# A change to a kernel

A Trainium2 kernel in Tile. Each change is traced through the code before it is run; then its result is given, and at the end why.

## The reference

~~~python
import jax, jax.numpy as jnp
from jax import lax
import numpy as np
D_MODEL = 2048
BATCH = 1
SEQ = 512
DEPTH = 1
CHUNK = 64
PLE_DIM = 256
EPS = 1e-6
ATT_HEAD_DIM = 64
ATT_WIDTH = D_MODEL // 2
ATT_HEADS = ATT_WIDTH // ATT_HEAD_DIM
BAND_CHUNKS = 9
MAX_REL_DIST = 256
GLA_HEADS = 4
GLA_WIDTH = D_MODEL // 2
GLA_DV = GLA_WIDTH // GLA_HEADS
GLA_KEY_WIDTH = GLA_WIDTH // 2
GLA_DK = GLA_KEY_WIDTH // GLA_HEADS
GLA_GATE_RANK = 16
GLA_GATE_TAU = 16.0
MIX_WIDTH = ATT_WIDTH + GLA_WIDTH
IN_SPLITS = (ATT_WIDTH, ATT_WIDTH, ATT_WIDTH,
             GLA_KEY_WIDTH, GLA_KEY_WIDTH,
             GLA_WIDTH, GLA_WIDTH,
             GLA_GATE_RANK)
IN_PROJ_WIDTH = sum(IN_SPLITS)
D_FF = 5632
CONV_WIDTH = 3
kernel_name = "hybrid_chunked_attn_gla_convffn_ple"
def rms_norm(x, w):
    xf = x.astype(jnp.float32)
    y = xf * lax.rsqrt(jnp.mean(xf * xf, axis=-1, keepdims=True) + EPS)
    return (y * w.astype(jnp.float32)).astype(x.dtype)
def split_cols(t, sizes):
    idx = [int(v) for v in np.cumsum(sizes)[:-1]]
    return jnp.split(t, idx, axis=-1)
def rel_pos_bias(table):
    q_idx = jnp.arange(CHUNK) + (BAND_CHUNKS - 1) * CHUNK
    k_idx = jnp.arange(BAND_CHUNKS * CHUNK)
    dist = jnp.clip(q_idx[:, None] - k_idx[None, :], -MAX_REL_DIST, MAX_REL_DIST) + MAX_REL_DIST
    return table[:, dist]
def chunked_band_attention(q, k, v, bias_table):
    B, T, H, hd = q.shape
    nc = T // CHUNK
    pad = (BAND_CHUNKS - 1) * CHUNK
    band = BAND_CHUNKS * CHUNK
    k_pad = jnp.pad(k, ((0, 0), (pad, 0), (0, 0), (0, 0)))
    v_pad = jnp.pad(v, ((0, 0), (pad, 0), (0, 0), (0, 0)))
    bias = rel_pos_bias(bias_table).astype(jnp.float32)[None]
    key_off = jnp.arange(band) - pad
    q_chunks = q.reshape(B, nc, CHUNK, H, hd).transpose(1, 0, 2, 3, 4)
    scale = hd ** -0.5
    neg = jnp.finfo(jnp.float32).min
    def one_chunk(args):
        c, qc = args
        start = c * CHUNK
        kb = lax.dynamic_slice_in_dim(k_pad, start, band, axis=1)
        vb = lax.dynamic_slice_in_dim(v_pad, start, band, axis=1)
        s = jnp.einsum('bqhd,bkhd->bhqk', qc, kb).astype(jnp.float32) * scale + bias
        valid = (start + key_off) >= 0
        s = jnp.where(valid[None, None, None, :], s, neg)
        pr = jax.nn.softmax(s, axis=-1).astype(vb.dtype)
        return jnp.einsum('bhqk,bkhd->bqhd', pr, vb)
    out = lax.map(one_chunk, (jnp.arange(nc), q_chunks))
    return out.transpose(1, 0, 2, 3, 4).reshape(B, T, H * hd)
def gated_linear_attention(q, k, v, log_a):
    B, T, H, dk = q.shape
    dv = v.shape[-1]
    nc = T // CHUNK
    def to_chunks(t):
        return t.reshape(B, nc, CHUNK, H, t.shape[-1]).transpose(0, 1, 3, 2, 4).astype(jnp.float32)
    qc = to_chunks(q) * (dk ** -0.5)
    kc = to_chunks(k)
    vc = to_chunks(v)
    b = jnp.cumsum(to_chunks(log_a), axis=3)
    b_last = b[:, :, :, -1:, :]
    q_dec = qc * jnp.exp(b)
    k_inv = kc * jnp.exp(-b)
    k_to_end = kc * jnp.exp(b_last - b)
    causal = jnp.tril(jnp.ones((CHUNK, CHUNK), dtype=bool))
    attn = jnp.where(causal, jnp.einsum('bnhid,bnhjd->bnhij', q_dec, k_inv), 0.0)
    o_intra = jnp.einsum('bnhij,bnhjv->bnhiv', attn, vc)
    chunk_update = jnp.einsum('bnhjd,bnhjv->bnhdv', k_to_end, vc)
    chunk_decay = jnp.exp(b_last[:, :, :, 0, :])
    def step(S, xs):
        upd, dec = xs
        return dec[..., None] * S + upd, S
    S0 = jnp.zeros((B, H, dk, dv), jnp.float32)
    _, S_prev = lax.scan(step, S0, (chunk_update.transpose(1, 0, 2, 3, 4),
                                    chunk_decay.transpose(1, 0, 2, 3)))
    S_prev = S_prev.transpose(1, 0, 2, 3, 4)
    o_inter = jnp.einsum('bnhid,bnhdv->bnhiv', q_dec, S_prev)
    o = o_intra + o_inter
    return o.transpose(0, 1, 3, 2, 4).reshape(B, T, H, dv)
def causal_depthwise_conv(u, w, bias):
    T = u.shape[1]
    up = jnp.pad(u, ((0, 0), (CONV_WIDTH - 1, 0), (0, 0)))
    y = bias
    for tap in range(CONV_WIDTH):
        y = y + up[:, tap:tap + T] * w[tap]
    return y
def setup_inputs(seed: int = 0) -> dict:
    key = jax.random.key(seed)
    ks = jax.random.split(key, 20)
    f32 = jnp.float32
    def nrm(k, shape, scale):
        return jax.random.normal(k, shape, f32) * scale
    def gain(k, shape):
        return 1.0 + 0.05 * jax.random.normal(k, shape, f32)
    return {
        "x": nrm(ks[0], (BATCH, SEQ, D_MODEL), 1.0),
        "p": nrm(ks[1], (DEPTH, BATCH, SEQ, PLE_DIM), 1.0),
        "norm_mix_w": gain(ks[2], (DEPTH, D_MODEL)),
        "w_in": nrm(ks[3], (DEPTH, D_MODEL, IN_PROJ_WIDTH), D_MODEL ** -0.5),
        "att_rel_bias": nrm(ks[4], (DEPTH, ATT_HEADS, 2 * MAX_REL_DIST + 1), 0.3),
        "w_gla_gate_up": nrm(ks[5], (DEPTH, GLA_GATE_RANK, GLA_KEY_WIDTH), GLA_GATE_RANK ** -0.5),
        "b_gla_gate": nrm(ks[6], (DEPTH, GLA_KEY_WIDTH), 0.5),
        "gla_norm_w": gain(ks[7], (DEPTH, GLA_DV)),
        "w_out": nrm(ks[8], (DEPTH, MIX_WIDTH, D_MODEL), MIX_WIDTH ** -0.5),
        "norm_ffn_w": gain(ks[9], (DEPTH, D_MODEL)),
        "w_ffn_up": nrm(ks[10], (DEPTH, D_MODEL, 2 * D_FF), D_MODEL ** -0.5),
        "w_ffn_conv": nrm(ks[11], (DEPTH, CONV_WIDTH, 2 * D_FF), CONV_WIDTH ** -0.5),
        "b_ffn_conv": nrm(ks[12], (DEPTH, 2 * D_FF), 0.02),
        "w_ffn_down": nrm(ks[13], (DEPTH, D_FF, D_MODEL), D_FF ** -0.5),
        "norm_ple_w": gain(ks[14], (DEPTH, D_MODEL)),
        "w_ple_gate": nrm(ks[15], (DEPTH, D_MODEL, D_MODEL), D_MODEL ** -0.5),
        "w_ple_proj": nrm(ks[16], (DEPTH, PLE_DIM, D_MODEL), PLE_DIM ** -0.5),
        "final_norm_w": gain(ks[17], (D_MODEL,)),
    }
def reference(x, p, norm_mix_w, w_in, att_rel_bias, w_gla_gate_up, b_gla_gate, gla_norm_w,
              w_out, norm_ffn_w, w_ffn_up, w_ffn_conv, b_ffn_conv, w_ffn_down,
              norm_ple_w, w_ple_gate, w_ple_proj, final_norm_w):
    B, T, _ = x.shape
    for i in range(DEPTH):
        h = rms_norm(x, norm_mix_w[i])
        proj = h @ w_in[i]
        q_a, k_a, v_a, q_g, k_g, v_g, r_g, gate_lr = split_cols(proj, IN_SPLITS)
        hs_a = (B, T, ATT_HEADS, ATT_HEAD_DIM)
        y_a = chunked_band_attention(q_a.reshape(hs_a), k_a.reshape(hs_a), v_a.reshape(hs_a),
                                     att_rel_bias[i])
        gate_logit = (gate_lr @ w_gla_gate_up[i] + b_gla_gate[i]).astype(jnp.float32)
        log_a = (jax.nn.log_sigmoid(gate_logit) / GLA_GATE_TAU).reshape(B, T, GLA_HEADS, GLA_DK)
        o_g = gated_linear_attention(q_g.reshape(B, T, GLA_HEADS, GLA_DK),
                                     k_g.reshape(B, T, GLA_HEADS, GLA_DK),
                                     v_g.reshape(B, T, GLA_HEADS, GLA_DV), log_a)
        o_g = rms_norm(o_g.astype(x.dtype), gla_norm_w[i]).reshape(B, T, GLA_WIDTH)
        y_g = o_g * jax.nn.silu(r_g)
        x = x + jnp.concatenate([y_a, y_g], axis=-1) @ w_out[i]
        h = rms_norm(x, norm_ffn_w[i])
        u = causal_depthwise_conv(h @ w_ffn_up[i], w_ffn_conv[i], b_ffn_conv[i])
        u_gate, u_val = jnp.split(u, 2, axis=-1)
        x = x + (jax.nn.gelu(u_gate) * u_val) @ w_ffn_down[i]
        h = rms_norm(x, norm_ple_w[i])
        g = jax.nn.sigmoid(h @ w_ple_gate[i])
        x = x + g * (p[i] @ w_ple_proj[i])
    return rms_norm(x, final_norm_w)
_drawn_inputs = setup_inputs
def setup_inputs(seed=0):
    import zlib
    import numpy as np
    out = dict(_drawn_inputs(seed))
    spreads = {}
    factors = {'gla_norm_w': 2.707, 'b_ffn_conv': 4.21, 'norm_ple_w': 21.289, 'att_rel_bias': 3.219}
    for name, (base, spread) in spreads.items():
        noise = np.random.default_rng([zlib.crc32(name.encode()), seed]).standard_normal(out[name].shape)
        drawn = base * np.exp(spread * noise) if base else spread * noise
        out[name] = __import__('jax').numpy.asarray(drawn.astype(out[name].dtype))
    for name, factor in factors.items():
        out[name] = (out[name] * factor).astype(out[name].dtype)
    return out
~~~

## The kernel

This version passes the check below. Parts that the changes do not touch are left out, as marked.

~~~python
from contextlib import ExitStack
import concourse.bass as bass
import concourse.tile as tile
from concourse import mybir
from concourse.masks import make_identity
from concourse._compat import with_exitstack
F32 = mybir.dt.float32
F32R = mybir.dt.float32r
I32 = mybir.dt.int32
AF = mybir.ActivationFunctionType
ALU = mybir.AluOpType
P = 128
T = 512
D = 2048
KD = D // P
CHUNK = 64
NCH = T // CHUNK
TT = T // P
EPS = 1e-6
DFF = 5632
FB = DFF // P
# ... lines 22 to 24 left out
OPS = ("R11", "R21", "R22", "N1", "T3", "N2", "T4")
PRODUCTS = {"P1": ("L11", "R11", "A"), "P2": ("L12", "R21", "B"), "P6": ("S2", "N2", "A"), "P5": ("S1", "N1", "C"),
            "P7": ("S3", "T3", "A"), "P3": ("S4", "R22", "C"), "P4": ("L22", "T4", "A")}
PLAIN = ("P1", "P2", "P6", "P5", "P7", "P3", "P4")
HALVES = ("P1", "P2", "P6", "P7", "P4", "P5", "P3")
# ... lines 30 to 34 left out
def encoder_block(ctx: ExitStack, tc: tile.TileContext, A, out):
    nc = tc.nc
    PSUM = bass.MemoryType.PSUM
    cp = ctx.enter_context(tc.tile_pool(name="const", bufs=1))
    tp = ctx.enter_context(tc.tile_pool(name="tmp", bufs=2))
    pg = ctx.enter_context(tc.tile_pool(name="pages", bufs=1))
    dp = ctx.enter_context(tc.tile_pool(name="dram", bufs=1, space=bass.MemoryType.DRAM))
    hctx = ExitStack()
    hp = hctx.enter_context(tc.tile_pool(name="h", bufs=1))
# ... lines 44 to 49 stand in the diff
    nc.gpsimd.memset(ones, 1.0)
    epst = cp.tile([P, 1], F32, name="epst")
    nc.gpsimd.memset(epst, EPS)
    warm = cp.tile([P, 1], F32, name="warm")
    nc.scalar.activation(warm, ones[:, 0:1], AF.Copy)
    pw = pa.tile([P, T], F32, tag="aux", name="pw")
    for _ in range(11):
        nc.tensor.matmul(pw[:, :P], ones, ones, start=True, stop=True)
    acc = cp.tile([P, T], F32, name="acc")
    rb = cp.tile([P, T], F32, name="rb")
    rtok = cp.tile([P, TT], F32, name="rtok")
    cw = cp.tile([P, 2 * FB, 4], F32, name="cw")
    counts = {}
    def page(ring, name, dt=F32, shape=(P, 1024)):
        tags = RINGS[ring]
        i = counts.get(ring, 0)
        counts[ring] = i + 1
        tag = tags[i % len(tags)]
        return page_pool(tag).tile(list(shape), dt, tag=tag, name=name)
# ... lines 69 to 76 left out
    def wtile(src, name, parts=1, between=None):
        n = src.shape[1]
        raw = page("wr", name + "_r")
        hi, lo = page("wh", name + "_h", F32R), page("wl", name + "_l", F32R)
# ... lines 81 to 93 left out
    def proj(po, srcs, acts, name, order=None):
        nk = len(acts)
        order = list(order or range(nk))
        per = 8
        tiles = {}
        for i, kt in enumerate(order):
            h = kt // per
            if h not in tiles:
                tiles[h] = srcs[h] if isinstance(srcs[h], tuple) else wtile(srcs[h], f"{name}_{h}")
            hi, lo = tiles[h]
            o = (kt % per) * P
            mm3(po, hi[:, o:o + P], lo[:, o:o + P], acts[kt], i == 0, i == nk - 1)
    def split(dst, src):
        nc.scalar.activation(dst[:, 0, :], src, AF.Copy)
        nc.vector.tensor_tensor(dst[:, 1, :], src, dst[:, 0, :].bitcast(F32), ALU.subtract)
    def split_scaled(dst, src, col):
        nc.scalar.activation(dst[:, 0, :], src, AF.Copy, scale=col)
# ... lines 111 to 121 stand in the diff
        for t in range(nt):
            for i, sumsq in enumerate(parts):
                nc.tensor.matmul(ms[:, t:t + 1], sumsq[:, t * P:(t + 1) * P], ones[:, 0:1],
                                 start=i == 0, stop=i == len(parts) - 1)
        w = tp.tile([P, 3 * TT], F32, tag="tok", name="tok")
        a, y, t = w[:, 0:nt], w[:, TT:TT + nt], w[:, 2 * TT:2 * TT + nt]
        nc.vector.tensor_scalar(a, ms[:, 0:nt], 1.0 / n, EPS, ALU.mult, ALU.add)
        nc.scalar.activation(y, a, AF.Sqrt)
        nc.vector.reciprocal(y, y)
        nc.vector.tensor_tensor(t, y, y, ALU.mult)
        nc.vector.scalar_tensor_tensor(t, t, -0.5, a, ALU.mult, ALU.mult)
        nc.vector.scalar_tensor_tensor(dst, t, 1.5, y, ALU.add, ALU.mult)
    def rstd_bc(rt):
        nt = rt.shape[1]
        dg = tp.tile([P, T], F32, tag="dg", name="dg", bufs=1)
        for t in range(nt):
            nc.vector.tensor_scalar(dg[:, t * P:(t + 1) * P], ident, rt[:, t:t + 1], None, ALU.mult)
        pb = psum_aux("pb")[:, :nt * P]
        nc.tensor.matmul(pb, ones, dg[:, :nt * P], start=True, stop=True)
        return pb
# ... lines 142 to 156 stand in the diff
    def xslot(i, name):
        return pairs[i % 8][:, i // 8, :]
    cols = cp.tile([P, 4 * KD + 6], F32, name="cols")
    nmix, nffn, nple, nfin = (cols[:, i * KD:(i + 1) * KD] for i in range(4))
    bgate = cols[:, 4 * KD:4 * KD + 4]
    gnw = cols[:, 4 * KD + 4:4 * KD + 6]
    h1 = []
    def load_input(kt):
        if kt == 0:
            nc.sync.dma_start(cols, A["cols"])
        xt = xslot(kt, f"x0_{kt}")
        nc.sync.dma_start(xt, A["x"][kt])
        h = slot(kt, f"h1_{kt}")
        split_scaled(h, xt, nmix[:, kt:kt + 1])
        h1.append(h)
        return xt
    def vproj(src, V, start=False):
        for c in range(2):
            ps = [psum_mm(f"v{c}_{t}") for t in range(TT)]
            for kp in range(KD // 2):
                first = start and c == 0
                xs = []
                if first and kp > 0:
                    xs.append(load_input(2 * kp))
                hi, lo = wtile(src[c, kp], f"wv{c}_{kp}", 2 if first and kp < 2 else 1,
# ... lines 182 to 206 left out
        r = tp.tile([P, T], F32, tag="sq", name="r")
# ... lines 208 to 210 left out
    with ExitStack() as mix:
# ... lines 212 to 341 left out
                        s3 = tp.tile([P, T], F32, tag="sq", name="s3")
# ... lines 343 to 360 left out
        with ExitStack() as actx:
# ... lines 362 to 410 left out
            def att_transpose(probs):
                PT = []
# ... lines 413 to 436 left out
            for b in range(9):
# ... lines 438 to 441 left out
                if b > 0:
                    PT = att_transpose(probs)
# ... lines 444 to 451 left out
    late.append(ctx.enter_context(tc.tile_pool(name="late", bufs=1, side="right", reuse_waits="tile")))
    xa = ctx.enter_context(tc.tile_pool(name="xa", bufs=1, side="right", reuse_waits="tile"))
    def scratch(name, shape):
        return dp.tile(list(shape), F32, name=name)
    def operand_scratch(name, kb):
        n = (min(4, kb), kb - 4)
# ... lines 458 to 478 stand in the diff
    for b in range(4):
        mix_pair(b)
    for j in range(4, 8):
# ... lines 482 to 498 stand in the diff
        for i in range(0, 4, 2):
            o = xtile(("R22", "T4")[i // 2], 0, "pp", F32)[:, 0, :].rearrange("p (s t) -> p s t", s=2)
            for s in range(2):
                m = 4 * m4 + i + s
                pp = psum_mm("pp")
                for k in range(2):
# ... lines 505 to 511 stand in the diff
    def aux_bank(name):
        nbank[0] += 1
# ... lines 514 to 629 stand in the diff
        for k in range(kb):
# ... lines 631 to 657 stand in the diff
    gd = [operand_scratch(f"g{i}", n // 2) for i, n in enumerate(CHUNKS)]
    x3d = scratch("x3d", (8, P, 2, T))
    def load_x(src, unit):
        unit.xs = page("c", "xs").rearrange("p (s t) -> p s t", s=2)
        nc.sync.dma_start(unit.xs, src[unit.u])
    def squares(t, first):
# ... lines 664 to 759 stand in the diff
        for k in range(n // 2):
            for second in range(2):
                f = f0 + k + second * n // 2
                order.append(f)
# ... lines 764 to 770 stand in the diff
    mids = streams[1:3] + [scratch("x2d_", (8, P, 2, T)), streams[3]]
# ... lines 772 to 867 stand in the diff
    import numpy as np
    k, m = w.shape
    return np.ascontiguousarray(w.reshape(k // 1024, 8, P, m // P, P).transpose(3, 0, 2, 1, 4).reshape(m // P, k // 1024, P, 1024))
def _vblocks(w):
    import numpy as np
    return np.ascontiguousarray(w.reshape(KD // 2, 2, P, 2, T).transpose(3, 0, 2, 1, 4).reshape(2, KD // 2, P, 1024))
def _layout(x, p, norm_mix_w, w_in, att_rel_bias, w_gla_gate_up, b_gla_gate, gla_norm_w,
            w_out, norm_ffn_w, w_ffn_up, w_ffn_conv, b_ffn_conv, w_ffn_down,
            norm_ple_w, w_ple_gate, w_ple_proj, final_norm_w):
# ... lines 877 to 897 left out
    for ci, n in enumerate(CHUNKS):
# ... lines 899 to 910 left out
    A = {}
    for n, a in arrays.items():
        A[n] = nc.dram_tensor("in_" + n, a.shape, mybir.dt.from_np(a.dtype), kind="ExternalInput").ap()
# ... lines 914 to 919 left out
~~~

## The check

Each version is built for the chip and then run in the instruction-level simulator with its race detector on. The run must end, and the outputs must be finite and agree with the reference within bounds. A version can fail by a data race, a semaphore race, a deadlock, NaN or inf, wrong values, a read of memory that it has not written, or a refusal by the build. The simulator fills memory that was never written with NaN and refuses most reads of bytes that still belong to an earlier tile. Tile gives a tile its slot at its first write; tiles of one tag take their slots in the order in which the code first writes them, while other ready work may be reordered; a deadlock over slots is found when the kernel is built. The race detector takes semaphore waits and drains, with what follows from them, as order. Queue order serves between TensorE's matmuls and transposes, except in the row-tile case below; on another engine it does not order a compute instruction's write after an earlier compute instruction's read, whatever the distance. It also counts as data races, when nothing orders them, two engines on one PSUM bank and 32-partition quadrant, reads included; two matmuls from different row tiles of one tiling mode into one bank and quadrant; and two Pool instructions in which different Q7 cores both read or both write the same 16 partitions, the cores being counted from each operand's start partition. A wait on an engine's compute instruction covers its earlier compute instructions. Most reads of SBUF or PSUM bytes last written under another tensor's name are refused, padding included.

## Change 1, to the kernel above

~~~diff
--- before.py
+++ after.py
@@ -44,6 +44,18 @@
     pctx = ExitStack()
     pm = pctx.enter_context(tc.tile_pool(name="pm", bufs=4, space=PSUM))
     pa = pctx.enter_context(tc.tile_pool(name="pa", bufs=4, space=PSUM))
+    class InOrder:
+        def __init__(self, engine):
+            self.engine, self.on = engine, False
+        def __getattr__(self, name):
+            f = getattr(self.engine, name)
+            def call(*args, **kw):
+                ins = f(*args, **kw)
+                if self.on:
+                    tc.keep_in_program_order(ins)
+                return ins
+            return call
+    vec, act, ten = InOrder(nc.vector), InOrder(nc.scalar), InOrder(nc.tensor)
     ident = cp.tile([P, P], F32, name="ident")
     make_identity(nc, ident)
     ones = cp.tile([P, P], F32, name="ones")
@@ -111,11 +123,11 @@
         nc.vector.scalar_tensor_tensor(dst[:, 1, :], src, col, dst[:, 0, :].bitcast(F32), ALU.mult, ALU.subtract)
     def sq_acc(src, first, cl=slice(0, T)):
         if first:
-            nc.scalar.activation(acc[:, cl], src, AF.Square)
+            act.activation(acc[:, cl], src, AF.Square)
         else:
             s = tp.tile([P, T], F32, tag="sq", name="sq")[:, cl]
-            nc.scalar.activation(s, src, AF.Square)
-            nc.vector.tensor_tensor(acc[:, cl], acc[:, cl], s, ALU.add)
+            act.activation(s, src, AF.Square)
+            vec.tensor_tensor(acc[:, cl], acc[:, cl], s, ALU.add)
     def rstd_tok(parts, n, dst):
         nt = parts[0].shape[1] // P
         ms = psum_aux("ms")
@@ -142,15 +154,15 @@
     def rstd_wide(sumsq, n, dst):
         c = sumsq.shape[1]
         ms = psum_aux("msw")[:, :c]
-        nc.tensor.matmul(ms, ones, sumsq, start=True, stop=True)
-        nc.scalar.activation(dst, ms, AF.Ln, scale=1.0 / n, bias=epst)
+        ten.matmul(ms, ones, sumsq, start=True, stop=True)
+        act.activation(dst, ms, AF.Ln, scale=1.0 / n, bias=epst)
         a = tp.tile([P, T], F32, tag="nwa", name="nwa", bufs=1)[:, :c]
         t = tp.tile([P, T], F32, tag="dg", name="nwt", bufs=1)[:, :c]
-        nc.vector.tensor_scalar(a, ms, 1.0 / n, EPS, ALU.mult, ALU.add)
-        nc.scalar.activation(dst, dst, AF.Exp, scale=-0.5)
-        nc.vector.tensor_tensor(t, dst, dst, ALU.mult)
-        nc.vector.scalar_tensor_tensor(t, t, -0.5, a, ALU.mult, ALU.mult)
-        nc.vector.scalar_tensor_tensor(dst, t, 1.5, dst, ALU.add, ALU.mult)
+        vec.tensor_scalar(a, ms, 1.0 / n, EPS, ALU.mult, ALU.add)
+        act.activation(dst, dst, AF.Exp, scale=-0.5)
+        vec.tensor_tensor(t, dst, dst, ALU.mult)
+        vec.scalar_tensor_tensor(t, t, -0.5, a, ALU.mult, ALU.mult)
+        vec.scalar_tensor_tensor(dst, t, 1.5, dst, ALU.add, ALU.mult)
     def slot(i, name, dt=F32R):
         return hp.tile([P, 2, T], dt, tag=f"h{i}", name=name)
     pairs = [pg.tile([P, 2, T], F32, tag=t, name=f"pair_{t}") for t in PAIR_TAGS]
@@ -458,21 +470,31 @@
         return {(op, g): dp.tile([P, n[g] * 256], F32, name=f"{name}_{op}{g}") for op in OPS for g in range(2)}
     def store_operand(xd, op, k, src):
         c = k % 4 * 256
-        nc.gpsimd.dma_start(xd[op, k // 4][:, c:c + 256], src)
+        nc.sync.dma_start(xd[op, k // 4][:, c:c + 256], src)
     def store_pair(xd, k, a, b, parts=None):
         t = page("x", "tp").rearrange("p (o t) -> p o t", o=4)
         a0, a1, b0, b1 = a[:, 0:256], a[:, 256:512], b[:, 0:256], b[:, 256:512]
         store_operand(xd, "R11", k, a0)
         store_operand(xd, "R21", k, b0)
         store_operand(xd, "R22", k, b1)
-        nc.vector.tensor_tensor(t[:, 0, :], a0, a1, ALU.subtract)
+        vec.tensor_tensor(t[:, 0, :], a0, a1, ALU.subtract)
         store_operand(xd, "N1", k, t[:, 0, :])
-        nc.vector.tensor_tensor(t[:, 1, :], b1, a1, ALU.subtract)
+        vec.tensor_tensor(t[:, 1, :], b1, a1, ALU.subtract)
         store_operand(xd, "T3", k, t[:, 1, :])
-        nc.vector.scalar_tensor_tensor(t[:, 2, :], t[:, 0, :], -1.0, b1, ALU.mult, ALU.subtract)
+        vec.scalar_tensor_tensor(t[:, 2, :], t[:, 0, :], -1.0, b1, ALU.mult, ALU.subtract)
         store_operand(xd, "N2", k, t[:, 2, :])
-        nc.vector.scalar_tensor_tensor(t[:, 3, :], t[:, 2, :], -1.0, b0, ALU.mult, ALU.subtract)
+        vec.scalar_tensor_tensor(t[:, 3, :], t[:, 2, :], -1.0, b0, ALU.mult, ALU.subtract)
         store_operand(xd, "T4", k, t[:, 3, :])
+    X_TAGS = [(op, g) for op in ("R11", "R21", "N2", "N1", "T3", "R22", "T4") for g in range(2)]
+    xb = []
+    def xtile(op, g, name, dt=F32R):
+        pool = xa if X_TAGS.index((op, g)) < 6 else xb[0]
+        return pool.tile([P, 2, 1024], dt, tag=f"{op}{g}", name=name)
+    pt = page("x", "pT").rearrange("p (k t) -> p k t", k=2)
+    nc.sync.dma_start(pt, A["p"].rearrange("k p t -> p k t"))
+    ps_ = xtile("N2", 1, "ps").rearrange("p h (k t) -> p k h t", k=2)
+    for k in range(2):
+        split(ps_[:, k], pt[:, k, :])
     mixd = operand_scratch("mix", 8)
     def mix_pair(b):
         store_pair(mixd, b, pairs[b][:, 0, :], pairs[b][:, 1, :])
@@ -482,17 +504,10 @@
         gate_block(j)
         mix_pair(j)
     hctx.close()
-    xb = ctx.enter_context(tc.tile_pool(name="xb", bufs=1, reuse_waits="tile"))
-    X_TAGS = [(op, g) for op in ("R11", "R21", "N2", "N1", "T3", "R22", "T4") for g in range(2)]
-    def xtile(op, g, name, dt=F32R):
-        pool = xa if X_TAGS.index((op, g)) < 6 else xb
-        return pool.tile([P, 2, 1024], dt, tag=f"{op}{g}", name=name)
+    xb.append(ctx.enter_context(tc.tile_pool(name="xb", bufs=1, reuse_waits="tile")))
+    pad = xb[0].tile([P, 8], F32, tag="pad", name="pad")
+    nc.gpsimd.memset(pad, 0.0)
     nc.sync.dma_start(cw, A["conv"])
-    pt = xtile("R22", 1, "pT", F32)[:, 0, :].rearrange("p (k t) -> p k t", k=2)
-    nc.sync.dma_start(pt, A["p"].rearrange("k p t -> p k t"))
-    ps_ = xtile("T4", 1, "ps").rearrange("p h (k t) -> p k h t", k=2)
-    for k in range(2):
-        split(ps_[:, k], pt[:, k, :])
     ppd = scratch("ppd", (8, 2, P, T))
     for m4 in range(4):
         hi, lo = wtile(A["w_ple_proj"][m4], f"wpp{m4}")
@@ -505,7 +520,7 @@
                     c0 = ((i + s) * 2 + k) * P
                     mm3(pp, hi[:, c0:c0 + P], lo[:, c0:c0 + P], ps_[:, k], k == 0, k == 1)
                 nc.scalar.activation(o[:, s, :], pp, AF.Copy)
-                nc.gpsimd.dma_start(ppd[m % 8, m // 8], o[:, s, :])
+                nc.sync.dma_start(ppd[m % 8, m // 8], o[:, s, :])
     pctx.close()
     pp_ = ctx.enter_context(tc.tile_pool(name="banks", bufs=1, space=PSUM, reuse_waits="tile"))
     nbank = [0]
@@ -514,116 +529,134 @@
         return pp_.tile([P, T], F32, tag=f"b{6 + nbank[0] % 2}", name=name)
     aux[0] = aux_bank
     class Stage:
-        def __init__(self, name, units, kb, xd, weights, after, last=PLAIN, begin=None, chained=False,
-                     dma_sums=False):
+        def __init__(self, name, units, kb, xd, weights, after, sums, edge, last=PLAIN, begin=None, chained=False):
             self.name, self.kb, self.xd, self.weights, self.after = name, kb, xd, weights, after
-            self.begin = begin or (lambda u: None)
-            self.chained, self.dma_sums, self.tail, self.quarter = chained, dma_sums, None, None
+            self.begin = begin
+            self.chained, self.tail, self.quarter = chained, None, None
             self.n = (4, kb - 4 - chained)
             self.x = {}
-            self.units = [Unit(self, u, last if i == len(units) - 1 else PLAIN)
+            n = len(units)
+            self.units = [Unit(self, u, last if i == n - 1 else PLAIN, edge if i in (0, n - 1) else sums)
                           for i, u in enumerate(units)]
             self.units[-1].last = True
             self.units[0].first = True
-        def prepare(self, op, g):
+        def load(self, op, g):
             w = self.n[g] * 256
             t = xtile(op, g, f"{self.name}_{op}{g}")
             self.x[op, g] = t
+            nc.sync.dma_start(t[:, 1, :w].bitcast(F32), self.xd[op, g][:, :w])
+        def split(self, op, g):
+            w = self.n[g] * 256
+            t = self.x[op, g]
             raw = t[:, 1, :w]
-            nc.sync.dma_start(raw.bitcast(F32), self.xd[op, g][:, :w])
-            nc.scalar.activation(t[:, 0, :w], raw.bitcast(F32), AF.Copy)
-            nc.vector.tensor_tensor(raw, raw.bitcast(F32), t[:, 0, :w].bitcast(F32), ALU.subtract)
-        def prepare_last(self, op):
-            t, c, src = self.x[op, 1], slice(768, 1024), self.tail[op]
-            nc.scalar.activation(t[:, 0, c], src, AF.Copy)
-            nc.vector.tensor_tensor(t[:, 1, c], src, t[:, 0, c].bitcast(F32), ALU.subtract)
+            act.activation(t[:, 0, :w], raw.bitcast(F32), AF.Copy)
+            vec.tensor_tensor(raw, raw.bitcast(F32), t[:, 0, :w].bitcast(F32), ALU.subtract)
+            if self.chained and g == 1:
+                c, src = slice(768, 1024), self.tail[op]
+                act.activation(t[:, 0, c], src, AF.Copy)
+                vec.tensor_tensor(t[:, 1, c], src, t[:, 0, c].bitcast(F32), ALU.subtract)
+    LOADS = {"dma": ("L11", "L12", "S1", "S3", "L22"), "dve": ("L11", "L12", "L21", "L22"),
+             "s3": ("L11", "L12", "L21", "L22")}
     class Unit:
-        def __init__(self, stage, u, order):
-            self.stage, self.u, self.order = stage, u, order
+        def __init__(self, stage, u, order, sums):
+            self.stage, self.u, self.order, self.sums = stage, u, order, sums
             self.first = self.last = False
-            self.w = {}
-            if stage.dma_sums:
-                self.raw = ("L11", "L12", "S1", "S2", "S3", "S4", "L22")
-                self.uses = dict(L11=2, L12=2, S1=2, S2=2, S3=1, S4=1, L22=1)
+            self.w, self.tag = {}, {}
+            if sums == "dma":
+                self.uses = dict(L11=2, L12=2, S1=2, S2=2, S3=1, L22=1)
+                self.made = {"S2", "S4"}
+                self.owed = 1
             else:
-                self.raw = ("L11", "L12", "S2", "S1", "L21", "S4", "L22")
-                self.uses = dict(L11=3, L12=2, S1=2, S2=2, L21=2, S4=1, L22=2)
-            self.summed = False
+                self.uses = dict(L11=3, L12=2, S1=2, S2=2, L21=2, L22=2)
+                self.made = {"S1", "S2", "S3", "S4"}
+                self.owed = 2
             self.parts = dict(C11=2, C12=2, C22=2, C21=1)
+            self.have = set()
+            self.o = None
             self.banks = {}
-    def base(unit):
-        return 7 * unit.index
+    free = [f"r{i}" for i in range(8)]
+    wanted = []
     def raw_page(unit, name):
-        s = base(unit) + unit.raw.index(name)
-        t = pg.tile([P, 1024], F32, tag=f"r{s % 8}", name=name.lower())
+        unit.tag[name] = free.pop(0)
+        t = pg.tile([P, 1024], F32, tag=unit.tag[name], name=name.lower())
         unit.w[name] = t
         return t
-    def load(s):
-        i, j = divmod(s, 7)
-        if i >= len(units):
-            return
-        unit, name = units[i], units[i].raw[j]
-        n = unit.stage.kb * P
-        src = lambda q: unit.stage.weights(unit.u, q)
-        if name[0] == "L":
-            nc.sync.dma_start(raw_page(unit, name)[:, :n], src(name))
-        elif unit.stage.dma_sums and name in ("S1", "S3"):
+    def issue():
+        while wanted:
+            unit, name = wanted[0]
+            if len(free) <= sum(u.owed for u in units[max(0, unit.index - 2):unit.index]):
+                return
+            wanted.pop(0)
+            n = unit.stage.kb * P
             t = raw_page(unit, name)[:, :n]
-            nc.sync.dma_start(t, src("L21"))
-            nc.gpsimd.dma_start(t, src("L22" if name == "S1" else "L11"), accum_op=ALU.add)
+            src = lambda q: unit.stage.weights(unit.u, q)
+            if name[0] == "L":
+                nc.sync.dma_start(t, src(name))
+            else:
+                nc.sync.dma_start(t, src("L21"))
+                nc.gpsimd.dma_start(t, src("L22" if name == "S1" else "L11"), accum_op=ALU.add)
     def used(unit, name):
         unit.uses[name] -= 1
         if unit.uses[name] == 0:
-            load(base(unit) + unit.raw.index(name) + 8)
-    def add(unit, name, p, q):
+            free.append(unit.tag[name])
+            issue()
+    def make(unit, name):
+        if name not in unit.made:
+            return
+        unit.made.discard(name)
         n = unit.stage.kb * P
-        t = unit.w[name] if name in unit.w else raw_page(unit, name)
-        nc.vector.tensor_tensor(t[:, :n], unit.w[p][:, :n], unit.w[q][:, :n], ALU.add)
-    def ensure(unit, name):
-        if name == "L21":
-            if not unit.summed:
-                unit.summed = True
-                ensure(unit, "S1")
-                add(unit, "L21", "L21", "L11")
+        w = lambda q: unit.w[q][:, :n]
+        if name == "S1":
+            unit.owed -= 1
+            vec.tensor_tensor(raw_page(unit, "S1")[:, :n], w("L21"), w("L22"), ALU.add)
+            used(unit, "L21")
+            used(unit, "L22")
+            if unit.sums == "s3":
+                unit.made.discard("S3")
+                nc.gpsimd.dma_start(w("L21"), w("L11"), accum_op=ALU.add)
                 used(unit, "L11")
-            return
-        if name[0] == "L" or name in unit.w:
-            return
-        p, q = {"S1": ("L21", "L22"), "S2": ("S1", "L11"), "S4": ("S2", "L12")}[name]
-        if p != "L21":
-            ensure(unit, p)
-        add(unit, name, p, q)
-        used(unit, p)
-        used(unit, q)
-    def operand(unit, prod):
-        name = PRODUCTS[prod][0]
-        return "L21" if name == "S3" and not unit.stage.dma_sums else name
+        elif name == "S2":
+            make(unit, "S1")
+            unit.owed -= 1
+            vec.tensor_tensor(raw_page(unit, "S2")[:, :n], w("S1"), w("L11"), ALU.add)
+            used(unit, "S1")
+            used(unit, "L11")
+        elif name == "S3":
+            make(unit, "S1")
+            if "S3" in unit.made or unit.sums == "dve":
+                vec.tensor_tensor(w("L21"), w("L21"), w("L11"), ALU.add)
+                used(unit, "L11")
+        else:
+            vec.tensor_tensor(w("S2"), w("S2"), w("L12"), ALU.add)
+            used(unit, "L12")
     def prep(i):
         if i >= len(steps):
             return
         unit, prod = steps[i]
-        name = operand(unit, prod)
+        name = PRODUCTS[prod][0]
         n = unit.stage.kb * P
-        ensure(unit, name)
-        raw = unit.w[name]
+        make(unit, name)
+        if prod == unit.order[0]:
+            make(unit, "S1")
+        if i + 1 < len(steps):
+            nxt, p = steps[i + 1]
+            if nxt is unit and not (PRODUCTS[p][0] == "S4" and "P6" not in unit.w and prod != "P6"):
+                if not (prod == "P6" and PRODUCTS[p][0] == "S4"):
+                    make(unit, PRODUCTS[p][0])
+        key = {"S4": "S2"}.get(name, "L21" if name == "S3" and unit.sums != "dma" else name)
+        raw = unit.w[key]
         hi, lo = page("wh", "wh", F32R), page("wl", "wl", F32R)
-        nc.scalar.activation(hi[:, :n], raw[:, :n], AF.Copy)
-        nc.vector.tensor_tensor(lo[:, :n], raw[:, :n], hi[:, :n].bitcast(F32), ALU.subtract)
+        act.activation(hi[:, :n], raw[:, :n], AF.Copy)
+        vec.tensor_tensor(lo[:, :n], raw[:, :n], hi[:, :n].bitcast(F32), ALU.subtract)
         unit.w[prod] = hi, lo
-        used(unit, name)
-        if i + 1 < len(steps):
-            nxt, np_ = steps[i + 1]
-            ensure(nxt, operand(nxt, np_))
-    def bank(unit, name):
-        if name not in unit.banks:
-            tag = "ABC".index(name) + 3 * (unit.index % 2)
-            unit.banks[name] = pp_.tile([P, T], F32, tag=f"b{tag}", name="acc" + name)
-            return unit.banks[name], True
-        return unit.banks[name], False
+        used(unit, key)
     def product(unit, prod):
         _, op, b = PRODUCTS[prod]
-        t, fresh = bank(unit, b)
-        t = t[:, 0:256]
+        fresh = b not in unit.banks
+        if fresh:
+            tag = "ABC".index(b) + 3 * (unit.index % 2)
+            unit.banks[b] = pp_.tile([P, T], F32, tag=f"b{tag}", name="acc" + b)
+        t = unit.banks[b][:, 0:256]
         hi, lo = unit.w[prod]
         st = unit.stage
         kb = st.kb
@@ -631,27 +664,26 @@
             x = st.x[op, k // 4]
             c = slice(k % 4 * 256, k % 4 * 256 + 256)
             w = slice(k * P, k * P + P)
-            end = k == kb - 1
             kw = {} if fresh else {"skip_group_check": True}
-            nc.tensor.matmul(t, hi[:, w], x[:, 0, c], start=fresh and k == 0, stop=False, **kw)
-            nc.tensor.matmul(t, hi[:, w], x[:, 1, c], start=False, stop=False, **kw)
-            nc.tensor.matmul(t, lo[:, w], x[:, 0, c], start=False, stop=end, **kw)
-        if not hasattr(unit, "o"):
+            ten.matmul(t, hi[:, w], x[:, 0, c], start=fresh and k == 0, stop=False, **kw)
+            ten.matmul(t, hi[:, w], x[:, 1, c], start=False, stop=False, **kw)
+            ten.matmul(t, lo[:, w], x[:, 0, c], start=False, stop=k == kb - 1, **kw)
+    def collect(unit, prod):
+        t = unit.banks[PRODUCTS[prod][2]][:, 0:256]
+        if unit.o is None:
             unit.o = page("u", "u").rearrange("p (s t) -> p s t", s=2)
-            unit.have = set()
-        q = {"P1": [("C11", 1)], "P2": [("C11", 1)], "P6": [("C12", 1)], "P5": [("C22", -1)],
-             "P7": [("C22", -1)], "P3": [("C12", 1)], "P4": [("C21", -1)]}[prod]
-        for quarter, sign in q:
-            s, h = int(quarter[1]) - 1, int(quarter[2]) - 1
-            dst = unit.o[:, s, 256 * h:256 * h + 256]
-            if quarter not in unit.have:
-                unit.have.add(quarter)
-                nc.scalar.activation(dst, t, AF.Copy, scale=float(sign))
-            else:
-                nc.vector.tensor_tensor(dst, dst, t, ALU.add if sign > 0 else ALU.subtract)
-            unit.parts[quarter] -= 1
-            if unit.last and st.quarter and unit.parts[quarter] == 0:
-                st.quarter(unit, quarter)
+        quarter, sign = {"P1": ("C11", 1), "P2": ("C11", 1), "P6": ("C12", 1), "P5": ("C22", -1),
+                         "P7": ("C22", -1), "P3": ("C12", 1), "P4": ("C21", -1)}[prod]
+        s, h = int(quarter[1]) - 1, int(quarter[2]) - 1
+        dst = unit.o[:, s, 256 * h:256 * h + 256]
+        if quarter not in unit.have:
+            unit.have.add(quarter)
+            act.activation(dst, t, AF.Copy, scale=float(sign))
+        else:
+            vec.tensor_tensor(dst, dst, t, ALU.add if sign > 0 else ALU.subtract)
+        unit.parts[quarter] -= 1
+        if unit.last and unit.stage.quarter and unit.parts[quarter] == 0:
+            unit.stage.quarter(unit, quarter)
     x_in = A["x"].rearrange("(s m) p t -> m p s t", s=2)
     streams = [x_in] + [scratch(f"x{i}d", (8, P, 2, T)) for i in range(1, 4)]
     h2d, h3d = operand_scratch("h2", 8), operand_scratch("h3", 8)
@@ -664,96 +696,83 @@
         for s in range(2):
             sq_acc(t[:, s, :], first and s == 0)
     def residual(dst, unit):
-        nc.vector.tensor_tensor(unit.xs, unit.o, unit.xs, ALU.add)
-        nc.gpsimd.dma_start(dst[unit.u], unit.xs)
+        vec.tensor_tensor(unit.xs, unit.o, unit.xs, ALU.add)
+        nc.sync.dma_start(dst[unit.u], unit.xs)
     def normed(xd, col, unit):
         m = unit.u
         for s in range(2):
-            nc.scalar.activation(unit.o[:, s, :], unit.xs[:, s, :], AF.Copy, scale=col[:, m + 8 * s:m + 8 * s + 1])
+            act.activation(unit.o[:, s, :], unit.xs[:, s, :], AF.Copy, scale=col[:, m + 8 * s:m + 8 * s + 1])
         store_pair(xd, m, unit.o[:, 0, :], unit.o[:, 1, :])
     def last_quarter(nxt, col):
         def quarter(unit, name):
             m, s, h = unit.u, int(name[1]) - 1, int(name[2]) - 1
             c = slice(256 * h, 256 * h + 256)
-            nc.vector.tensor_tensor(unit.xs[:, s, c], unit.o[:, s, c], unit.xs[:, s, c], ALU.add)
-            nc.scalar.activation(unit.o[:, s, c], unit.xs[:, s, c], AF.Copy, scale=col[:, m + 8 * s:m + 8 * s + 1])
+            vec.tensor_tensor(unit.xs[:, s, c], unit.o[:, s, c], unit.xs[:, s, c], ALU.add)
+            act.activation(unit.o[:, s, c], unit.xs[:, s, c], AF.Copy, scale=col[:, m + 8 * s:m + 8 * s + 1])
             a0, a1, b0, b1 = (unit.o[:, i // 2, 256 * (i % 2):256 * (i % 2) + 256] for i in range(4))
             if name == "C11":
                 t = page("x", "tp").rearrange("p (o t) -> p o t", o=4)
                 nxt().tail = dict(R11=a0, R21=b0, R22=b1, N1=t[:, 0, :], T3=t[:, 1, :], N2=t[:, 2, :], T4=t[:, 3, :])
             t = nxt().tail
             if name == "C12":
-                nc.vector.tensor_tensor(t["N1"], a0, a1, ALU.subtract)
-                nc.vector.scalar_tensor_tensor(t["N2"], t["N1"], -1.0, b1, ALU.mult, ALU.subtract)
-                nc.vector.tensor_tensor(t["T3"], b1, a1, ALU.subtract)
+                vec.tensor_tensor(t["N1"], a0, a1, ALU.subtract)
+                vec.scalar_tensor_tensor(t["N2"], t["N1"], -1.0, b1, ALU.mult, ALU.subtract)
+                vec.tensor_tensor(t["T3"], b1, a1, ALU.subtract)
             if name == "C21":
-                nc.vector.scalar_tensor_tensor(t["T4"], t["N2"], -1.0, b0, ALU.mult, ALU.subtract)
+                vec.scalar_tensor_tensor(t["T4"], t["N2"], -1.0, b0, ALU.mult, ALU.subtract)
         return quarter
-    def after_norm(src_dst, xd, col):
+    def after_norm(dst, xd, col):
         def after(unit):
             first = unit.first
+            sq = lambda h: sq_acc(unit.xs[:, h, :], first and h == 0)
             if unit.last:
-                return [lambda: nc.gpsimd.dma_start(src_dst[unit.u], unit.xs), lambda: squares(unit.xs, first)], True
-            return [None, lambda: residual(src_dst, unit), lambda: squares(unit.xs, first),
-                    lambda: normed(xd, col, unit)], False
+                return [(0, lambda: nc.sync.dma_start(dst[unit.u], unit.xs)), (2, lambda: sq(0)), (4, lambda: sq(1))]
+            return [(0, lambda: residual(dst, unit)), (1, lambda: normed(xd, col, unit)), (3, lambda: sq(0)),
+                    (4, lambda: sq(1))]
         return after
     def after_add(dst):
-        def after(unit):
-            return [None, lambda: residual(dst, unit)], False
-        return after
+        return lambda unit: [(2 if unit.first else 0, lambda: residual(dst, unit))]
     rb2 = rb[:, None, :].broadcast_to([P, 2, T])
     held = {}
     def after_up(unit):
-        f, c = unit.u, None
-        tasks = []
+        f = unit.u
         def scale():
-            if unit.first:
-                rstd_wide(acc, D, rb)
-            nc.vector.tensor_tensor(unit.o, unit.o, rb2, ALU.mult)
+            vec.tensor_tensor(unit.o, unit.o, rb2, ALU.mult)
             unit.c = page("c", "cv").rearrange("p (s t) -> p s t", s=2)
         def tap(s, j):
             blk = s * FB + f
             u, c = unit.o[:, s, :], unit.c[:, s, :]
             if j == 2:
-                nc.scalar.activation(c, u, AF.Identity, scale=cw[:, blk, 2:3], bias=cw[:, blk, 3:4])
+                act.activation(c, u, AF.Identity, scale=cw[:, blk, 2:3], bias=cw[:, blk, 3:4])
             else:
                 d = 2 - j
-                nc.vector.scalar_tensor_tensor(c[:, d:], u[:, :T - d], cw[:, blk, j:j + 1], c[:, d:], ALU.mult, ALU.add)
+                vec.scalar_tensor_tensor(c[:, d:], u[:, :T - d], cw[:, blk, j:j + 1], c[:, d:], ALU.mult, ALU.add)
         def gate():
-            nc.scalar.activation(unit.c[:, 0, :], unit.c[:, 0, :], AF.Gelu_apprx_tanh)
             g = unit.c[:, 1, :]
-            nc.vector.tensor_tensor(g, unit.c[:, 0, :], g, ALU.mult)
+            vec.tensor_tensor(g, unit.c[:, 0, :], g, ALU.mult)
             ci, k, second = unit.slot
             if not second:
                 held[0] = g
             else:
                 store_pair(gd[ci], k, held[0], g)
-        tasks.append(scale)
-        for s in range(2):
-            tasks.append(lambda s=s: [tap(s, 2), tap(s, 1), tap(s, 0)])
-        tasks.append(gate)
-        return tasks, False
-    def begin_gate(unit):
+        return [(0, scale), (0, lambda: tap(0, 2)), (0, lambda: tap(1, 2)), (1, lambda: [tap(0, 1), tap(0, 0)]),
+                (2, lambda: act.activation(unit.c[:, 0, :], unit.c[:, 0, :], AF.Gelu_apprx_tanh)),
+                (2, lambda: [tap(1, 1), tap(1, 0)]), (3, gate)]
+    def load_gate(unit):
         load_x(streams[3], unit)
         unit.pp = page("x", "ppl").rearrange("p (s t) -> p s t", s=2)
         nc.sync.dma_start(unit.pp, ppd[unit.u].rearrange("s p t -> p s t"))
-    def gated(unit, c=slice(0, T)):
-        o, w = unit.o[:, :, c], c.stop - c.start
-        if unit.first:
-            rstd_wide(acc, D, rb)
-        nc.vector.tensor_tensor(o, o, rb[:, None, c].broadcast_to([P, 2, w]), ALU.mult)
-        nc.scalar.activation(o, o, AF.Sigmoid)
-        nc.vector.tensor_tensor(o, o, unit.pp[:, :, c], ALU.mult)
-        nc.vector.tensor_tensor(unit.xs[:, :, c], unit.xs[:, :, c], o, ALU.add)
-        for s in range(2):
-            sq_acc(unit.xs[:, s, c], unit.first and s == 0, c)
+    def gate_steps(unit, c=slice(0, T)):
+        o, w, xs = unit.o[:, :, c], c.stop - c.start, unit.xs[:, :, c]
+        sq = lambda h: sq_acc(xs[:, h, :], unit.first and h == 0, c)
+        return [(0, lambda: vec.tensor_tensor(o, o, rb[:, None, c].broadcast_to([P, 2, w]), ALU.mult)),
+                (0, lambda: act.activation(o, o, AF.Sigmoid)),
+                (1, lambda: vec.tensor_tensor(o, o, unit.pp[:, :, c], ALU.mult)),
+                (2, lambda: vec.tensor_tensor(xs, xs, o, ALU.add)), (3, lambda: sq(0)), (4, lambda: sq(1))]
     def after_gate(unit):
-        def finished():
-            gated(unit)
-            nc.gpsimd.dma_start(x3d[unit.u], unit.xs)
-        return [None, finished], False
+        return gate_steps(unit) + [(3, lambda: nc.sync.dma_start(x3d[unit.u], unit.xs))]
     blk2 = lambda w: lambda m, q: w[m + 8 * (q[1] == "2"), int(q[2]) - 1]
-    stages = [Stage("wo", list(range(8)), 8, mixd, blk2(A["w_out"]), after_norm(streams[1], h2d, nffn),
+    stages = [Stage("wo", list(range(8)), 8, mixd, blk2(A["w_out"]), after_norm(streams[1], h2d, nffn), "s3", "dma",
                     begin=lambda u: load_x(streams[0], u))]
     order, f0, slots = [], 0, {}
     for ci, n in enumerate(CHUNKS):
@@ -764,7 +783,7 @@
                 slots[f] = (ci, k, second)
         f0 += n
     stages.append(Stage("up", order, 8, h2d, lambda f, q: A["w_up"][f + FB * (q[1] == "2"), int(q[2]) - 1], after_up,
-                        chained=True, dma_sums=True))
+                        "dma", "dma", chained=True))
     stages[0].quarter = last_quarter(lambda: stages[1], nffn)
     for u in stages[1].units:
         u.slot = slots[u.u]
@@ -772,96 +791,98 @@
     for ci, n in enumerate(CHUNKS):
         stages.append(Stage(f"dn{ci}", list(range(8)), n // 2, gd[ci], blk2(A[f"w_dn{ci}"]),
                             after_add(mids[ci + 1]) if ci < 2 else after_norm(streams[3], h3d, nple),
-                            begin=lambda u, s=mids[ci]: load_x(s, u)))
-    stages.append(Stage("pg", list(range(8)), 8, h3d, blk2(A["w_ple_gate"]), after_gate, last=HALVES,
-                        begin=begin_gate, chained=True))
+                            "dve", "dma", begin=lambda u, s=mids[ci]: load_x(s, u)))
+    stages.append(Stage("pg", list(range(8)), 8, h3d, blk2(A["w_ple_gate"]), after_gate, "s3", "s3", last=HALVES,
+                        begin=load_gate, chained=True))
     stages[4].quarter = last_quarter(lambda: stages[5], nple)
     units = [u for st in stages for u in st.units]
     steps = []
     for i, u in enumerate(units):
         u.index = i
         steps += [(u, p) for p in u.order]
-    for s in range(8):
-        load(s)
-    for op in [PRODUCTS[p][1] for p in stages[0].units[0].order]:
+    for u in units:
+        wanted += [(u, name) for name in LOADS[u.sums]]
+    issue()
+    agenda = [[] for _ in range(len(steps) + 14)]
+    for a, b in zip(stages, stages[1:]):
+        i0 = 7 * a.units[-1].index
+        for n, p in enumerate(b.units[0].order):
+            op = PRODUCTS[p][1]
+            done = [PRODUCTS[q][1] for q in a.units[-1].order].index(op)
+            for g in range(2):
+                start = max(done + 1, 3) if g and b.chained else done + 1
+                agenda[i0 + start].append((0, lambda b=b, op=op, g=g: b.load(op, g)))
+                agenda[i0 + (6 + n if g else max(done + 4, n + 3))].append((1, lambda b=b, op=op, g=g: b.split(op, g)))
+    x3 = {}
+    out2 = out.rearrange("(s m) p t -> m p s t", s=2)
+    lo_half, hi_half = slice(0, 256), slice(256, T)
+    def reload(i):
+        t = xtile(("R11", "R21")[i // 2], i % 2, "x3", F32)
+        for j in range(2):
+            m = 2 * i + j
+            if m < 6:
+                x3[m] = t[:, j, :].rearrange("p (s t) -> p s t", s=2)
+                nc.sync.dma_start(x3[m], x3d[m])
+    def weigh(m):
+        for s in range(2):
+            act.activation(x3[m][:, s, :], x3[m][:, s, :], AF.Copy, scale=nfin[:, m + 8 * s:m + 8 * s + 1])
+    end = len(steps) - 7
+    for n in range(2):
+        agenda[end + 1].append((0, lambda n=n: reload(n)))
+        agenda[end + 2].append((0, lambda n=n: reload(2 + n)))
+    for m in range(6):
+        agenda[end + 4 + m // 3].append((2, lambda m=m: weigh(m)))
+    for op in [PRODUCTS[p][1] for p in PLAIN]:
         for g in range(2):
-            stages[0].prepare(op, g)
+            stages[0].load(op, g)
+            stages[0].split(op, g)
     prep(0)
     prep(1)
-    pending = []
-    x3 = {}
+    for e in (vec, act, ten):
+        e.on = True
+    for i, (unit, prod) in enumerate(steps):
+        j = i % 7
+        st = unit.stage
+        if j == (6 if st.name == "dn0" and unit.first else 0) and st.begin:
+            st.begin(unit)
+        todo = sorted(agenda[i], key=lambda x: x[0])
+        for k, f in todo:
+            if k == 0:
+                f()
+        prep(i + 2)
+        product(unit, prod)
+        for k, f in todo:
+            if k:
+                f()
+        if j == 6 and unit.first and st.chained:
+            rstd_wide(acc, D, rb)
+        if unit is units[-1] and j == 6:
+            for e in (vec, act, ten):
+                e.on = False
+        collect(unit, prod)
+        if unit is units[-1]:
+            if prod == "P4":
+                for _, f in gate_steps(unit, lo_half):
+                    f()
+        elif j == 6:
+            for at, f in st.after(unit):
+                agenda[i + 1 + at].append((2, f))
     def rms_tokens(parts):
         rt = tp.tile([P, TT], F32, tag="rt", name="rt")[:, :2]
         rstd_tok(parts, D, rt)
         return rstd_bc(rt)
-    def reload(i):
-        t = xtile(("R11", "R21")[i // 2], i % 2, "x3", F32)
-        for j in range(2):
-            m = 2 * i + j
-            if m < 7:
-                x3[m] = t[:, j, :].rearrange("p (s t) -> p s t", s=2)
-                nc.sync.dma_start(x3[m], x3d[m])
-    out2 = out.rearrange("(s m) p t -> m p s t", s=2)
     def finish(c, pb):
         for m in range(8):
-            t = x3[m]
-            for s in range(2):
-                b = m + 8 * s
-                nc.vector.scalar_tensor_tensor(t[:, s, c], t[:, s, c], nfin[:, b:b + 1], pb, ALU.mult, ALU.mult)
-            nc.sync.dma_start(out2[m][:, :, c], t[:, :, c])
-    for i, (unit, prod) in enumerate(steps):
-        j = i % 7
-        st = unit.stage
-        if j == 0 and not unit.first:
-            st.begin(unit)
-        prep(i + 2)
-        final = unit is units[-1]
-        si = stages.index(st)
-        if (unit.last or unit.first) and si + unit.last < len(stages):
-            nxt = stages[si + 1] if unit.last else st
-            if (unit.last and si + 1 < len(stages)) or (unit.first and si > 0):
-                at = j if unit.last else 7 + j
-                done = {PRODUCTS[p][1]: n for n, p in enumerate(stages[stages.index(nxt) - 1].units[-1].order)}
-                for n, p in enumerate(nxt.units[0].order):
-                    op = PRODUCTS[p][1]
-                    for g in range(2):
-                        when = max(done[op] + 1, n + 1 + 3 * g)
-                        if when == at and (op, g) not in nxt.x:
-                            nxt.prepare(op, g)
-        if unit.first and st.chained:
-            st.prepare_last(PRODUCTS[unit.order[min(j + 1, 6)]][1]) if 0 < j < 6 else None
-            if j == 0:
-                for p in unit.order[:2]:
-                    st.prepare_last(PRODUCTS[p][1])
-        product(unit, prod)
-        if pending:
-            left = 7 - j
-            for _ in range(-(-len(pending) // left)):
-                task = pending.pop(0)
-                if task:
-                    task()
-        if j == 6 and unit.first:
-            st.begin(unit)
-        if final and prod in ("P1", "P2"):
-            for n in range(2):
-                reload(2 * (prod == "P2") + n)
-        if final and prod == "P4":
-            lo_half = slice(0, 256)
-            gated(unit, lo_half)
-            x3[unit.u] = unit.xs
-            pb0 = rms_tokens([acc[:, lo_half]])
-        if j == 6 and not final:
-            tasks, now = st.after(unit)
-            assert not pending
-            if now:
-                for t in tasks:
-                    if t:
-                        t()
-            else:
-                pending = list(tasks)
-    hi_half = slice(256, T)
-    gated(unit, hi_half)
+            t = x3[m][:, :, c]
+            nc.vector.tensor_tensor(t, t, pb[:, None, :].broadcast_to([P, 2, 256]), ALU.mult)
+            (nc.sync if m % 2 else nc.scalar).dma_start(out2[m][:, :, c], t)
+    pb0 = rms_tokens([acc[:, lo_half]])
+    for _, f in gate_steps(unit, hi_half):
+        f()
     pb1 = rms_tokens([acc[:, hi_half]])
+    for m in (6, 7):
+        x3[m] = units[m - 8].xs
+        weigh(m)
     finish(lo_half, pb0)
     finish(hi_half, pb1)
 def _blocks(w):
~~~

### Trace

1. Hunks in order.
   - `InOrder` wraps the vector, scalar and tensor engines; `keep_in_program_order` applies while `on` is true.
   - `sq_acc` and `rstd_wide` use the wrappers (acc, rb, tags sq, nwa, dg, an aux bank).
   - `store_operand` moves from the Pool queue to sync. `xtile` moves up; pT becomes a page of ring x, ps_ becomes N21 in `xa`.
   - `xb` becomes a list, with a 32-byte `pad` that Pool memsets.
   - `Stage` and `Unit` get modes dma, dve and s3; raw pages r0..r7 come from a `free` list instead of modulo 8.
   - `product` is split from `collect`. An `agenda` replaces `pending`.
   - The tail reloads x3 for m < 6, and `weigh` applies nfin ahead of the final multiply.

2. Can `free.pop(0)` meet an empty list, or a page be missing when read? Unit 0 (dma) takes r0..r4, leaving 3. Unit 1 must keep more than unit 0's owed 1, so it takes L11 and L12; free is 1.
   - prep P2 of unit 0 makes S2 on r7. L11 then reaches 0 and goes to unit 1's L21.
   - prep P5 frees S1, which becomes unit 1's L22.
   - P7 frees L12 (through S4) and S3: free is 2, against owed 2, so it stops. P3 gives 3 and unit 2's L11; P4 gives unit 2's L12; free is 2.
   - Unit 1 (s3) takes S1 and then S2 from those two. L11 reaches 0 at S2 and gives unit 2's L21; P5 gives L22. The state repeats.

3. Mode changes. Unit 6 (s3) before unit 7 (dma): freed pages serve S1, S3 and L22 in turn, and one remains against owed 1. P3 and P4 then load unit 8's L11 and L12, leaving 1 for unit 7's S2. In dve, L11 ends at S3 in prep P5, where L11 and S1 free two pages for the next L21 and L22. A dma unit before a dve or s3 unit ends with two free, which S1 and S2 need. No pop is empty, and each S1 finds L21 and L22 loaded.

4. Do the use counts match the reads? In dma: L11 serves P1 and S2; L12 serves P2 and S4; S1 serves S2 and P5; S2 serves P6 and P3; S3 and L22 serve one product each. In dve and s3: L11 adds S3, L21 serves S1 and P7, L22 serves S1 and P4. S4 overwrites S2 in place, so it must follow P6. In PLAIN it is made by prep P7, in HALVES by prep P5, both later. The s3 sum is `nc.gpsimd.dma_start(w("L21"), w("L11"), accum_op=ALU.add)`. The Trainium skill puts accumulating DMAs on GpSimd, as here, and warns that one loses writes that land beside it. L21's load and S1's read precede it in code as accesses to the same tile, and P7's read follows, so Tile's waits surround it.

5. Stage boundary x tiles. Could `load` write a tile that a product still reads? `done` equals n, since each last unit before a boundary uses PLAIN; the load is at done+1 and the old reader at done. Splits run at n+4 (g 0) and n+6 (g 1, after that step's product). The new product n is at n+7, so both halves exist. For chained stages, unit 6's `normed` runs at step 1, and g 1 loads from step 3, so blocks 4..6 are already stored.

6. Tails. R11's tail is split at step 6 and needs C11, finished by P2 at step 1. R21's needs C21, collected at step 6; its split is at 7. N2's needs C12 at step 5; its split is at 8. T4's is split at 12. The tail's source in ring u is replaced no earlier than the second next allocation, at step 14. In `pg`, `ppl` is now allocated at step 7 while the tail page is live until 12. Does ring x have two pages? The old loop already allocated the next unit's ppl at j 0 before `gated` read the earlier one, and the next claim on the tail's page with two pages is at step 14. No inversion.

7. Ring c. wo's xs of unit u is read until step 4 of u+1; u+2 allocates at its step 0, so two pages suffice. In up, the held page ends at `gate` (offset 3), before the following `scale`. dn0's first begin is at j 6, past the last gate. In pg, the xs of units 6 and 7 are the final two pages and stay unreplaced.

8. Can program order close a cycle over slots? The kept operations deadlock if a same-tag tile is first written before an older one's last access in code, with the access stuck behind it on that engine. Raw pages are appended to `free` after the last access. wh and wl would be an inversion if their rings had only two pages: prep(i+2) stands before product(i). Product(i) is TensorE work whose inputs all stand earlier, so a wait of ACT or DVE on it still ends. The ring's length is left out.

9. Aux banks at the end. pb1 falls on pb0's tag, because two aux calls separate them, and `finish(lo_half, pb0)` is written after pb1's matmul. Is that a cycle? `e.on = False` is set at the last unit's j 6, so none of these is kept. finish(lo) needs weigh(7), which needs the hi gate and its squares but nothing of pb1. The matmul waits and the readers proceed.

10. rb and acc. The previous last unit's squares run at offsets 2 and 4 of the first chained unit; `rstd_wide` runs at j 6, after them. up's first `scale` and pg's first gate follow at the next step. pg's first Square into acc comes at offset 3 after that, later than the read.

11. Tail values. HALVES finishes C11 and C21 by P4, so the lo gate has its columns. reload(0) and (1) write R11 at end+1, after P1; (2) and (3) take R21 at end+2, after P2. With m < 6, call 3 creates a tile that nothing accesses, hence no slot. x3d[5] is stored at offset 3 during unit 6, before the reload. `x3[m] = units[m - 8].xs` gives units -2 and -1 for 6 and 7. Scaling by nfin and then by pb gives the old product; each multiply has one PSUM input.

12. Early writes. ps_ in N21 is read by the ple matmuls before stage 0 loads N21, in code order. pT is loaded whole before `split`. gd[0] is filled long before dn0; gd[2]'s last pair is stored in dn0, while dn2 loads it in dn1's last unit. The pad adds 32 bytes; the space total cannot be formed.

13. Forecast: no fault follows from the printed lines. The riskiest new access is the s3 accumulate into L21, closed by its place between S1's read and P7's read of one tile. The remaining risk is in the hidden rings, the space and the ordering call. The version is expected to pass.

Verdict before the run: it passes the check (chance of passing: 74 in 100).

### Result

The version passed the check. It also gave the right result on a Trainium2 chip.

## Why change 1 passed

A near version produced NaN or inf:

~~~text
NonfiniteError: x3d_5328 has 131072 nan elements, 100%
~~~

From that version to this one:

~~~diff
--- before.py
+++ after.py
@@ -821,5 +821,5 @@
         for j in range(2):
             m = 2 * i + j
-            if m < 7:
+            if m < 6:
                 x3[m] = t[:, j, :].rearrange("p (s t) -> p s t", s=2)
                 nc.sync.dma_start(x3[m], x3d[m])
@@ -831,6 +831,6 @@
         agenda[end + 1].append((0, lambda n=n: reload(n)))
         agenda[end + 2].append((0, lambda n=n: reload(2 + n)))
-    for m in range(7):
-        agenda[end + (4, 4, 4, 4, 5, 5, 5)[m]].append((2, lambda m=m: weigh(m)))
+    for m in range(6):
+        agenda[end + 4 + m // 3].append((2, lambda m=m: weigh(m)))
     for op in [PRODUCTS[p][1] for p in PLAIN]:
         for g in range(2):
@@ -881,6 +881,7 @@
         f()
     pb1 = rms_tokens([acc[:, hi_half]])
-    x3[7] = unit.xs
-    weigh(7)
+    for m in (6, 7):
+        x3[m] = units[m - 8].xs
+        weigh(m)
     finish(lo_half, pb0)
     finish(hi_half, pb1)
~~~

The place where the near version broke is the reload of `x3d` during the last unit. With `end = len(steps) - 7`, `after_gate` of the unit before the last puts its store, `(3, lambda: nc.sync.dma_start(x3d[unit.u], unit.xs))`, on agenda step end+3. `reload(2)` and `reload(3)` run at end+2.

A reload of block 6 there therefore stands in code before its store, and Tile follows code order: it keeps the later store behind the read and does not turn the two round.

The near version had `if m < 7:`, so `reload(3)` read `x3d[6]` while it still held the simulator's NaN fill. A block is 128 × 2 × 512 = 131072 elements, exactly the message's count, all NaN. The message does not print the index; block 6 is the likely one, as the only block that the two versions load differently.

Now `if m < 6:` stops at `x3d[5]`, whose store falls at end-4. Blocks 6 and 7 come from `x3[m] = units[m - 8].xs`, that is units -2 and -1, still in their pages and scaled by `weigh` after all gate steps.

The deciding rule, that a read must follow its write in code, comes from the code and the check's NaN fill.

The trace in hindsight. The forecast was right. Step 11 decided it: it limits the reload to m < 6, puts the store of `x3d[5]` ahead of it and takes blocks 6 and 7 from `xs`. It did not work out that block 6's store, at end+3, comes after the reload at end+2. Steps 6, 7 and 8 rested on the sizes of rings u, x, c, wh and wl, which are left out; step 12 left the space total open, and the ordering call was unseen. The pass settles these for the build and the simulator, and the chip run gave the right result.

To carry over. When stores and reloads of a DRAM scratch are both deferred to agenda steps, compute both step numbers for the last blocks, and check that each store precedes its reload in code order.
